# A change to a kernel

A Trainium2 kernel in Tile. Each change is traced through the code before it is run; then its result is given, and at the end why.

## The reference

~~~python
import math
import jax, jax.numpy as jnp
from jax import lax
import numpy as np
D_MODEL = 1024
BATCH = 1
SEQ = 1024
DEPTH = 1
PLE_DIM = 256
MIX_WIDTH = D_MODEL
POOL_WIDTH = MIX_WIDTH // 2
POOL_WINDOWS = (2, 4, 8, 16)
N_POOL_GROUPS = len(POOL_WINDOWS)
POOL_GROUP = POOL_WIDTH // N_POOL_GROUPS
HEAD_DIM = 64
ATTN_WIDTH = MIX_WIDTH - POOL_WIDTH
N_Q_HEADS = ATTN_WIDTH // HEAD_DIM
N_KV_HEADS = 2
GQA_GROUP = N_Q_HEADS // N_KV_HEADS
KV_WIDTH = N_KV_HEADS * HEAD_DIM
IN_WIDTH = POOL_WIDTH + ATTN_WIDTH + 2 * KV_WIDTH
WINDOW = 128
BLOCK = 128
D_FF = 4 * D_MODEL
LN_EPS = 1e-5
DEEPNORM_ALPHA = (2 * DEPTH) ** 0.25
DEEPNORM_BETA = (8 * DEPTH) ** -0.25
NEG_INF = -1e30
kernel_name = "hymba_pool_swa_deepnorm_layer"
def layer_norm(x, g, b):
    xf = x.astype(jnp.float32)
    mu = jnp.mean(xf, axis=-1, keepdims=True)
    xc = xf - mu
    var = jnp.mean(xc * xc, axis=-1, keepdims=True)
    y = xc * lax.rsqrt(var + LN_EPS) * g.astype(jnp.float32) + b.astype(jnp.float32)
    return y.astype(x.dtype)
def alibi_slopes(n_heads):
    h = jnp.arange(1, n_heads + 1, dtype=jnp.float32)
    return jnp.exp2(-8.0 * h / n_heads)
def pool_mixer(u, w_pool, pool_scale):
    B, S, _ = u.shape
    uf = u.astype(jnp.float32)
    cs = jnp.pad(jnp.cumsum(uf, axis=1), ((0, 0), (1, 0), (0, 0)))
    t = jnp.arange(S)
    outs = []
    for g, w in enumerate(POOL_WINDOWS):
        sl = slice(g * POOL_GROUP, (g + 1) * POOL_GROUP)
        c = cs[..., sl]
        lo = jnp.maximum(t + 1 - w, 0)
        win_sum = c[:, 1:] - c[:, lo]
        count = (t + 1 - lo).astype(jnp.float32)[None, :, None]
        outs.append(win_sum / count - uf[..., sl])
    d = jnp.stack(outs, axis=2).astype(u.dtype)
    y = jnp.einsum('bsgc,gcd->bsgd', d, w_pool).reshape(B, S, POOL_WIDTH)
    return y * pool_scale
def sliding_window_attention(q, k, v, sinks):
    B, S = q.shape[:2]
    nb = S // BLOCK
    qb = q.reshape(B, nb, BLOCK, N_KV_HEADS, GQA_GROUP, HEAD_DIM)
    def band(a):
        ab = a.reshape(B, nb, BLOCK, N_KV_HEADS, HEAD_DIM)
        prev = jnp.pad(ab, ((0, 0), (1, 0), (0, 0), (0, 0), (0, 0)))[:, :-1]
        return jnp.concatenate([prev, ab], axis=2)
    kb, vb = band(k), band(v)
    scale = 1.0 / math.sqrt(HEAD_DIM)
    scores = jnp.einsum('bnqkgd,bnjkd->bnkgqj', qb, kb).astype(jnp.float32) * scale
    qi = jnp.arange(BLOCK)
    kj = jnp.arange(2 * BLOCK)
    dist = (qi[:, None] + BLOCK - kj[None, :])
    in_band = (dist >= 0) & (dist < WINDOW)
    key_pos = jnp.arange(nb)[:, None] * BLOCK - BLOCK + kj[None, :]
    mask = in_band[None] & (key_pos >= 0)[:, None, :]
    slopes = alibi_slopes(N_Q_HEADS).reshape(N_KV_HEADS, GQA_GROUP)
    bias = -slopes[:, :, None, None] * dist.astype(jnp.float32)[None, None]
    scores = jnp.where(mask[None, :, None, None], scores + bias[None, None], NEG_INF)
    sink = sinks.astype(jnp.float32).reshape(1, 1, N_KV_HEADS, GQA_GROUP, 1, 1)
    m = jnp.maximum(jnp.max(scores, axis=-1, keepdims=True), sink)
    e = jnp.exp(scores - m)
    denom = jnp.sum(e, axis=-1, keepdims=True) + jnp.exp(sink - m)
    probs = (e / denom).astype(v.dtype)
    out = jnp.einsum('bnkgqj,bnjkd->bnqkgd', probs, vb)
    return out.reshape(B, S, ATTN_WIDTH)
def setup_inputs(seed: int = 0) -> dict:
    key = jax.random.key(seed)
    ks = jax.random.split(key, 16)
    f32 = jnp.float32
    def nrm(k, shape, std):
        return jax.random.normal(k, shape, f32) * std
    return {
        "x": nrm(ks[0], (BATCH, SEQ, D_MODEL), 1.0),
        "p": nrm(ks[1], (DEPTH, BATCH, SEQ, PLE_DIM), 1.0),
        "w_in": nrm(ks[2], (DEPTH, D_MODEL, IN_WIDTH), D_MODEL ** -0.5),
        "w_pool": nrm(ks[3], (DEPTH, N_POOL_GROUPS, POOL_GROUP, POOL_GROUP), POOL_GROUP ** -0.5),
        "pool_scale": 1.0 + nrm(ks[4], (DEPTH, POOL_WIDTH), 0.1),
        "attn_sinks": nrm(ks[5], (DEPTH, N_Q_HEADS), 0.5),
        "w_out": nrm(ks[6], (DEPTH, MIX_WIDTH, D_MODEL), MIX_WIDTH ** -0.5 * DEEPNORM_BETA),
        "ln1_g": 1.0 + nrm(ks[7], (DEPTH, D_MODEL), 0.05),
        "ln1_b": nrm(ks[8], (DEPTH, D_MODEL), 0.02),
        "w_ff1": nrm(ks[9], (DEPTH, D_MODEL, D_FF), D_MODEL ** -0.5),
        "w_ff2": nrm(ks[10], (DEPTH, D_FF, D_MODEL), D_FF ** -0.5 * DEEPNORM_BETA),
        "ln2_g": 1.0 + nrm(ks[11], (DEPTH, D_MODEL), 0.05),
        "ln2_b": nrm(ks[12], (DEPTH, D_MODEL), 0.02),
        "w_ple": nrm(ks[13], (DEPTH, PLE_DIM, D_MODEL), PLE_DIM ** -0.5),
        "w_ple_gate": nrm(ks[14], (DEPTH, D_MODEL, D_MODEL), D_MODEL ** -0.5),
        "b_ple_gate": nrm(ks[15], (DEPTH, D_MODEL), 0.02),
    }
def reference(x, p, w_in, w_pool, pool_scale, attn_sinks, w_out, ln1_g, ln1_b,
              w_ff1, w_ff2, ln2_g, ln2_b, w_ple, w_ple_gate, b_ple_gate):
    B, S, _ = x.shape
    h = x
    for i in range(DEPTH):
        z = h @ w_in[i]
        u_pool = z[..., :POOL_WIDTH]
        q = z[..., POOL_WIDTH:POOL_WIDTH + ATTN_WIDTH].reshape(B, S, N_Q_HEADS, HEAD_DIM)
        k = z[..., POOL_WIDTH + ATTN_WIDTH:POOL_WIDTH + ATTN_WIDTH + KV_WIDTH].reshape(B, S, N_KV_HEADS, HEAD_DIM)
        v = z[..., POOL_WIDTH + ATTN_WIDTH + KV_WIDTH:].reshape(B, S, N_KV_HEADS, HEAD_DIM)
        y_pool = pool_mixer(u_pool, w_pool[i], pool_scale[i])
        y_attn = sliding_window_attention(q, k, v, attn_sinks[i])
        mix = jnp.concatenate([y_pool, y_attn], axis=-1) @ w_out[i]
        h = layer_norm(DEEPNORM_ALPHA * h + mix, ln1_g[i], ln1_b[i])
        ff = jnp.square(jax.nn.relu(h @ w_ff1[i])) @ w_ff2[i]
        h = layer_norm(DEEPNORM_ALPHA * h + ff, ln2_g[i], ln2_b[i])
        gate = jax.nn.sigmoid(h @ w_ple_gate[i] + b_ple_gate[i])
        h = h + gate * (p[i] @ w_ple[i])
    return h
_drawn_inputs = setup_inputs
def setup_inputs(seed=0):
    import zlib
    import numpy as np
    out = dict(_drawn_inputs(seed))
    spreads = {}
    factors = {'attn_sinks': 8.0, 'ln1_b': 3.163, 'ln2_b': 3.22, 'b_ple_gate': 8.0}
    for name, (base, spread) in spreads.items():
        noise = np.random.default_rng([zlib.crc32(name.encode()), seed]).standard_normal(out[name].shape)
        drawn = base * np.exp(spread * noise) if base else spread * noise
        out[name] = __import__('jax').numpy.asarray(drawn.astype(out[name].dtype))
    for name, factor in factors.items():
        out[name] = (out[name] * factor).astype(out[name].dtype)
    return out
~~~

## The kernel

This version passes the check below.

~~~python
import concourse.bass as bass
import concourse.tile as tile
from concourse import mybir
from concourse.masks import make_identity
from concourse._compat import with_exitstack
from contextlib import ExitStack
F32 = mybir.dt.float32
F32R = mybir.dt.float32r
AF = mybir.ActivationFunctionType
ALU = mybir.AluOpType
P = 128
D = 1024
S = 1024
HALF = 512
NT = S // P
NK = D // P
DFF = 4096
NPAIR = DFF // P // 2
NQUAD = NPAIR // 2
NH = 8
HD = 64
LN_EPS = 1e-5
ALPHA = 2.0 ** 0.25
WINDOWS = (2, 4, 8, 16)
PAD = 16
SLOPES = [2.0 ** -(h + 1) for h in range(NH)]
FIRST = ((3, 0, 1), (0, 0, 2), (1, 0, 2), (2, 0, 2), (3, 1, 2), (0, 2, 4), (1, 2, 4), (3, 2, 4), (2, 2, 4), (0, 4, 8), (3, 4, 6), (1, 4, 8), (2, 4, 8), (3, 6, 8))
PRODUCTS = {
    1: (((0, 0, 1), (1, 1, 1)), ((0, 0, 1), (1, 1, 1)), ((0, 0, 1), (1, 1, 1))),
    2: (((1, 0, 1), (1, 1, 1)), ((0, 0, 1),), ((1, 0, 1), (1, 1, -1))),
    3: (((0, 0, 1),), ((0, 1, 1), (1, 1, -1)), ((0, 1, 1),)),
    4: (((1, 1, 1),), ((1, 0, 1), (0, 0, -1)), ((1, 0, 1),)),
    5: (((0, 0, 1), (0, 1, 1)), ((1, 1, 1),), ((0, 0, -1), (0, 1, 1))),
    6: (((1, 0, 1), (0, 0, -1)), ((0, 0, 1), (0, 1, 1)), ((1, 1, 1),)),
    7: (((0, 1, 1), (1, 1, -1)), ((1, 0, 1), (1, 1, 1)), ((0, 0, 1),)),
}
SEQUENCE = (1, 5, 4, 3, 7, 6, 2)
MERGE = {7: 4, 6: 3}
QORDER = (6, 7, 0, 1, 2, 3, 4, 5)
NKEEP = 2
STEPS = {
    "a11": ("11", "A", False),
    "s2": ("T2", "B", False),
    "s3": ("T3", "Y", False),
    "s1": ("T1", "Z", False),
    "a12": ("21", "A", True),
    "s4": ("22", "Z", True),
    "a22": ("T4", "Y", True),
}
BLOCK = {"a11": 0, "a12": 1, "a21": 2, "a22": 3}
NPRE = 8
PLAIN = 4
HALVES = (slice(0, HALF), slice(HALF, D))
NLAST = NPAIR - 4
AHEAD = 4
@with_exitstack
def layer(ctx, tc, xT, x, pT, w_in, w_pool, pscale, sinks, w_out, ln1, w1, w2, ln2, w_ple, w_gate, bgate, bias, rcount, out):
    nc = tc.nc
    PSUM = bass.MemoryType.PSUM
    cp = ctx.enter_context(tc.tile_pool(name="cp", bufs=1))
    sb = ctx.enter_context(tc.tile_pool(name="sb", bufs=1))
    uid = [0]
    def nm(s):
        uid[0] += 1
        return f"{s}_{uid[0]}"
    def big(shape, dt=F32R):
        return sb.tile(shape, dt, tag="c", bufs=6, name=nm("c"))
    def wt(shape, dt=F32R):
        return sb.tile(shape, dt, tag="w", bufs=2, name=nm("w"))
    def nat(shape, dt=F32):
        return sb.tile(shape, dt, tag="n", bufs=8, name=nm("n"))
    def stage(shape):
        return sb.tile(shape, F32, tag="st", bufs=2, name=nm("st"))
    def small(shape):
        return cp.tile(shape, F32, tag="sm", bufs=10, name=nm("sm"))
    def high(dst, src, scale=None):
        if scale is None:
            nc.scalar.copy(out=dst, in_=src)
        else:
            nc.scalar.mul(out=dst, in_=src, mul=scale)
    def low(eng, dst, src, hi):
        return eng.tensor_tensor(out=dst, in0=src, in1=hi.bitcast(F32), op=ALU.subtract)
    def load_split(dst_h, dst_l, src, shape, eng, st=None, queue=None):
        st = stage(shape) if st is None else st
        load = (queue or nc.sync).dma_start(out=st, in_=src)
        high(dst_h, st)
        low(eng, dst_l, st, dst_h)
        return load
    def mm3(o, ah, al, bh, bl, first, last, more=False):
        nc.tensor.matmul(o, ah, bh, start=first, stop=False, skip_group_check=more)
        nc.tensor.matmul(o, ah, bl, start=False, stop=False, skip_group_check=more)
        nc.tensor.matmul(o, al, bh, start=False, stop=last, skip_group_check=more)
    def add(o, a, b, op=ALU.add):
        nc.vector.tensor_tensor(out=o, in0=a, in1=b, op=op)
    ident = cp.tile([P, P], F32, name="ident")
    make_identity(nc, ident)
    mhalf = cp.tile([P, 1], F32, name="mhalf")
    nc.vector.memset(mhalf, -0.5)
    small([P, 16])
    cp.tile([P, 56], F32, name="pad0")
    nat([P, D])
    stage([P, D])
    wt([P, 2, NK, P])
    h_dram = [tc.dram_tile([P, D], F32, name=f"hd{n}") for n in range(NT)]
    t_dram = [tc.dram_tile([P, 4, 2 * P], F32, name=f"td{n}") for n in range(2 * NT)]
    s_dram = [tc.dram_tile([P, 2, HALF], F32, name=f"sd{q}") for q in range(NQUAD - NKEEP)]
    g_dram = {t: [tc.dram_tile([P, 2, HALF], F32, name=f"g{t}{i}") for i in range(2)] for t in ("T1", "T2", "T3", "T4")}
    f_dram = [tc.dram_tile([P, 2, 2, 2, HALF], F32, name=f"fd{q}") for q in range(NQUAD - NKEEP)]
    pa_ctx = ExitStack()
    pa = pa_ctx.enter_context(tc.tile_pool(name="pa", bufs=1))
    ps_ctx = ExitStack()
    ps = ps_ctx.enter_context(tc.tile_pool(name="ps", bufs=1, space=PSUM))
    def keep(shape, dt=F32R):
        return pa.tile(shape, dt, tag="k", bufs=3, name=nm("k"))
    def tmp(shape, dt=F32):
        return pa.tile(shape, dt, tag="tmp", bufs=1, name=nm("tmp"))
    def row(shape, dt=F32):
        return pa.tile(shape, dt, tag="h", bufs=6, name=nm("h"))
    wp = pa.tile([P, 2, 4, P], F32R, name="wp")
    tmp([P, 2, HALF])
    row([P, PAD + HALF])
    halo = pa.tile([P, 4, PAD], F32, name="halo")
    sink_sb = pa.tile([P, NH], F32, name="sink_sb")
    psc = pa.tile([P, 4], F32, name="psc")
    rc = pa.tile([P, PAD], F32, name="rc")
    nd = pa.tile([P, 2 * P], F32, name="nd")
    pa.tile([P, HALF], F32, tag="yl", bufs=1, name=nm("yl"))
    pa.tile([P, 64], F32, name="pad")
    keep([P, 2, 2, HALF])
    pa.tile([P, 2, 4, P], F32R, tag="pp", bufs=2, name=nm("pp"))
    def acc_ps():
        return ps.tile([P, HALF], F32, tag="mm", bufs=3, name=nm("mm"))
    def tr_ps():
        return ps.tile([P, 4, P], F32, tag="pt", bufs=2, name=nm("pt"))
    xs = [[big([P, 2, 4, HALF]) for _ in range(2)] for _ in range(2)]
    def load_x(t):
        for kp in range(4):
            d = xs[t][kp // 2][:, :, (kp % 2) * 2 : (kp % 2) * 2 + 2, :]
            load_split(d[:, 0], d[:, 1], xT[t, kp], None, nc.vector, nat([P, 2, HALF]))
    def z_mm(o, w, t, k):
        xk = xs[t][k // 4]
        mm3(o, w[:, 0, k, :], w[:, 1, k, :], xk[:, 0, k % 4, :], xk[:, 1, k % 4, :], k == 0, k == NK - 1)
    loads = []
    def z_tile(c, t, home=None):
        w = (home or wt)([P, 2, NK, P])
        loads.append(load_split(w[:, 0], w[:, 1], w_in[c], [P, NK, P], nc.vector))
        o = acc_ps()
        for k in range(NK):
            z_mm(o, w, t, k)
        return o
    def z_first():
        w = [wt([P, 2, NK, P]) for _ in range(2)] + [big([P, 2, NK, P])]
        raw = [stage([P, NK, P]) for _ in range(2)]
        xr = [nat([P, 2, HALF]) for _ in range(4)]
        raw.append(nat([P, NK, P]))
        def w_part(c, a, b):
            load_split(w[c][:, 0, a:b], w[c][:, 1, a:b], w_in[c, :, a:b], None, nc.vector, raw[c][:, a:b], nc.scalar if a == 0 else None)
        def x_part(a, b):
            d = xs[0][a // 4][:, :, a % 4 : a % 4 + b - a, :]
            load_split(d[:, 0], d[:, 1], xT[0, a // 2, :, a % 2 : a % 2 + b - a, :], None, nc.vector, xr[a // 2][:, a % 2 : a % 2 + b - a])
        for c, a, b in FIRST:
            if c < 3:
                w_part(c, a, b)
            else:
                x_part(a, b)
        os = [acc_ps() for _ in range(3)]
        for k in range(NK - 2):
            for c in range(3):
                z_mm(os[c], w[c], 0, k)
        for c in range(3):
            for k in range(NK - 2, NK):
                z_mm(os[c], w[c], 0, k)
        return os
    KH = [None] * 2
    def keys(t, o):
        KH[t] = keep([P, 2, 2, HALF])
        for g in range(2):
            r = slice(g * HD, (g + 1) * HD)
            high(KH[t][0:HD, 0, g, :], o[r, :])
            high(KH[t][HD:P, 0, g, :], o[r, :])
            low(nc.vector, KH[t][0:HD, 1, g, :], o[r, :], KH[t][0:HD, 0, g, :])
            low(nc.vector, KH[t][HD:P, 1, g, :], o[r, :], KH[t][HD:P, 0, g, :])
    VV = [None]
    def values(t, o):
        if t == 0:
            VV[0] = keep([P, NT, 2, 2, HD])
        vt = row([P, HALF])
        copied = nc.scalar.copy(out=vt, in_=o)
        pv = tr_ps()
        for b in range(4):
            nc.tensor.transpose(pv[:, b, :], vt[:, b * P : (b + 1) * P], ident)
        v4 = pv.rearrange("p b (g d) -> p b g d", g=2)
        dst = VV[0][:, 4 * t : 4 * t + 4]
        for g in range(2):
            high(dst[:, :, g, 0, :], v4[:, :, g, :])
            low(nc.vector, dst[:, :, g, 1, :], v4[:, :, g, :], dst[:, :, g, 0, :])
        return copied
    QQ = [[None] * 4 for _ in range(2)]
    def queries(t, half):
        for j in (2 * half, 2 * half + 1):
            o = first[2] if t == j == 0 else z_tile(2 + j, t, big if t == 0 and j == 1 else None)
            q = nat([P, 2, HALF], F32R)
            QQ[t][j] = q
            for i in range(2):
                r = slice(i * HD, (i + 1) * HD)
                sc = HD ** -0.5 / SLOPES[2 * j + i]
                high(q[0:HD, i, :], o[r, :], sc)
                nc.vector.scalar_tensor_tensor(
                    out=q[HD:P, i, :], in0=o[r, :], scalar=sc, in1=q[0:HD, i, :].bitcast(F32),
                    op0=ALU.mult, op1=ALU.subtract,
                )
    mixA = [None] * 2
    def attention(n):
        t, c = n // 4, (n % 4) * P
        yt = pa.tile([P, 4, P], F32, tag="y", bufs=2, name=nm("y"))
        lo = 0 if n else 1
        k0 = lo * P
        for g in range(2):
            e = pa.tile([P, 4, 2 * P + 1], F32, tag="e", bufs=2, name=nm("e"))
            st = small([P, 16])
            for j in range(2):
                s = ps.tile([P, 2, 2 * P], F32, tag="s", bufs=2, name=nm("s"))
                for i in range(2):
                    ql = QQ[t][2 * g + j][:, i, c : c + P]
                    if n % 4:
                        parts = [(slice(0, 2 * P), KH[t], c - P, 2 * P)]
                    elif n:
                        parts = [(slice(0, P), KH[t - 1], HALF - P, P), (slice(P, 2 * P), KH[t], c, P)]
                    else:
                        parts = [(slice(P, 2 * P), KH[t], c, P)]
                    for dst, kt, kk, kn in parts:
                        nc.tensor.matmul(s[:, i, dst], ql, kt[:, 0, g, kk : kk + kn], start=True, stop=False)
                        nc.tensor.matmul(s[:, i, dst], ql, kt[:, 1, g, kk : kk + kn], start=False, stop=True)
                for i in range(2):
                    h = 4 * g + 2 * j + i
                    nc.vector.tensor_tensor_reduce(
                        out=e[:, 2 * j + i, k0 : 2 * P], in0=s[:, i, k0 : 2 * P], in1=nd[:, k0 : 2 * P],
                        scale=-SLOPES[h], scalar=sink_sb[:, h : h + 1], op0=ALU.add, op1=ALU.min,
                        accum_out=st[:, 2 * j + i : 2 * j + i + 1],
                    )
            nc.gpsimd.tensor_copy(out=e[:, :, 2 * P], in_=sink_sb[:, 4 * g : 4 * g + 4])
            for i in range(4):
                nc.scalar.activation(
                    out=e[:, i, k0 : 2 * P + 1], in_=e[:, i, k0 : 2 * P + 1], func=AF.Exp,
                    bias=st[:, i : i + 1], scale=-1.0, accum_out=st[:, 8 + i : 9 + i],
                )
            nc.vector.reciprocal(out=st[:, 12:16], in_=st[:, 8:12])
            for i in range(4):
                nc.vector.tensor_scalar(
                    out=e[:, i, k0 : 2 * P], in0=e[:, i, k0 : 2 * P], scalar1=st[:, 12 + i : 13 + i], scalar2=None, op0=ALU.mult
                )
            av = ps.tile([P, HALF], F32, tag="av", bufs=1, name=nm("av"))
            for kb in range(lo, 2):
                pt = tr_ps()
                for i in range(4):
                    nc.tensor.transpose(pt[:, i, :], e[:, i, kb * P : (kb + 1) * P], ident)
                pp = pa.tile([P, 2, 4, P], F32R, tag="pp", bufs=2, name=nm("pp"))
                high(pp[:, 0], pt)
                low(nc.vector, pp[:, 1], pt, pp[:, 0])
                blk = n - 1 + kb
                nc.tensor.matmul(av, VV[0][:, blk, g], pp[:, 0], start=(kb == lo), stop=False)
                nc.tensor.matmul(av, VV[0][:, blk, g], pp[:, 1], start=False, stop=(kb == 1))
            yl = pa.tile([P, HALF], F32, tag="yl", bufs=1, name=nm("yl"))
            nc.scalar.copy(out=yl[0:HD], in_=av[HD:P, :])
            nc.vector.tensor_tensor(
                out=yt[g * HD : (g + 1) * HD].rearrange("p a b -> p (a b)"), in0=av[0:HD, :], in1=yl[0:HD], op=ALU.add
            )
        if n % 4 == 0:
            mixA[t] = big([P, 2, 4, HALF])
        m = mixA[t]
        high(m[:, 0, :, c : c + P], yt)
        low(nc.gpsimd, m[:, 1, :, c : c + P], yt, m[:, 0, :, c : c + P])
    mixP = [None] * 2
    nc.gpsimd.memset(halo, 0.0)
    steps = [(gi, t) for t in range(2) for gi in (3, 2, 1, 0)]
    ahead = []
    def pooling(n):
        for _ in range(n):
            while steps and len(ahead) < 2:
                gi, t = steps.pop(0)
                ahead.append((gi, t, z_tile(6 + gi, t)))
            pool_group(*ahead.pop(0))
    def pool_group(gi, t, o):
        win = WINDOWS[gi]
        u = row([P, PAD + HALF])
        nc.gpsimd.tensor_copy(out=u[:, 0:PAD], in_=halo[:, gi, :])
        nc.scalar.copy(out=u[:, PAD:], in_=o)
        if t == 0:
            nc.gpsimd.tensor_copy(out=halo[:, gi, :], in_=u[:, HALF : HALF + PAD])
        sums = [row([P, PAD + HALF]) for _ in range(2)]
        cur, a, side = 1, u, 0
        while cur < win:
            d0 = 2 * cur - 1
            b = sums[side]
            nc.gpsimd.tensor_tensor(out=b[:, d0:], in0=a[:, d0:], in1=a[:, d0 - cur : PAD + HALF - cur], op=ALU.add)
            a, side, cur = b, 1 - side, 2 * cur
        dd = sums[side][:, PAD:]
        nc.vector.scalar_tensor_tensor(
            out=dd, in0=a[:, PAD:], scalar=1.0 / win, in1=u[:, PAD:], op0=ALU.mult, op1=ALU.subtract
        )
        if t == 0:
            f = win - 1
            nc.gpsimd.tensor_tensor(out=dd[:, 0:f], in0=a[:, PAD : PAD + f], in1=rc[:, 0:f], op=ALU.mult)
            nc.gpsimd.tensor_tensor(out=dd[:, 0:f], in0=dd[:, 0:f], in1=u[:, PAD : PAD + f], op=ALU.subtract)
        dT = tmp([P, 2, HALF], F32R)
        high(dT[:, 0], dd)
        low(nc.vector, dT[:, 1], dd, dT[:, 0])
        y = acc_ps()
        mm3(y, wp[:, 0, gi, :], wp[:, 1, gi, :], dT[:, 0], dT[:, 1], True, True)
        if mixP[t] is None:
            mixP[t] = big([P, 2, 4, HALF])
        m = mixP[t]
        high(m[:, 0, gi, :], y, psc[:, gi : gi + 1])
        nc.vector.scalar_tensor_tensor(
            out=m[:, 1, gi, :], in0=y, scalar=psc[:, gi : gi + 1], in1=m[:, 0, gi, :].bitcast(F32),
            op0=ALU.mult, op1=ALU.subtract,
        )
    pz = tr_ps()
    for b in range(16):
        nc.tensor.transpose(pz[:, b % 4, :], ident, ident)
    first = z_first()
    keys(0, first[0])
    nc.sync.dma_start(out=sink_sb, in_=sinks.partition_broadcast(P))
    nc.vector.tensor_scalar(out=sink_sb, in0=sink_sb, scalar1=-1.0, scalar2=None, op0=ALU.mult)
    nc.sync.dma_start(out=psc, in_=pscale)
    nc.sync.dma_start(out=rc, in_=rcount.partition_broadcast(P))
    nc.sync.dma_start(out=nd, in_=bias)
    copied = values(0, first[1])
    hn = [None] * NT
    def layer_norm(y, gb, root=False):
        st = small([P, 2, 6])
        for i in range(2):
            nc.vector.bn_stats(out=st[:, i, :], in_=y[:, i * HALF : (i + 1) * HALF])
        mv = small([P, 8])
        nc.vector.bn_aggr(out=mv[:, 0:2], in_=st.rearrange("p a b -> p (a b)"))
        v, r0, e, r, m = (mv[:, i : i + 1] for i in range(2, 7))
        nc.vector.tensor_scalar(out=v, in0=mv[:, 1:2], scalar1=LN_EPS, scalar2=None, op0=ALU.add)
        if root:
            nc.vector.reciprocal(out=r0, in_=v)
            nc.scalar.activation(out=r0, in_=r0, func=AF.Sqrt)
        else:
            nc.gpsimd.tensor_tensor(out=r0, in0=v, in1=mhalf, op=ALU.pow)
        nc.vector.scalar_tensor_tensor(out=e, in0=r0, scalar=v, in1=r0, op0=ALU.mult, op1=ALU.mult)
        nc.vector.tensor_scalar(out=e, in0=e, scalar1=-0.5, scalar2=1.5, op0=ALU.mult, op1=ALU.add)
        nc.vector.tensor_tensor(out=r, in0=r0, in1=e, op=ALU.mult)
        nc.vector.tensor_scalar(out=m, in0=mv[:, 0:1], scalar1=-1.0, scalar2=None, op0=ALU.mult)
        nc.scalar.activation(out=y, in_=y, func=AF.Identity, bias=m, scale=1.0)
        nc.vector.scalar_tensor_tensor(out=y, in0=y, scalar=r, in1=gb[0], op0=ALU.mult, op1=ALU.mult)
        add(y, y, gb[1])
    def flip(y, b, t, d):
        b4 = b.rearrange("p (q k c) -> p q k c", q=4, k=NK)
        nc.vector.transpose(out=b4, in_=y.rearrange("p (k q r) -> p q k r", k=NK, q=4))
        nc.sync.dma_start(out=d, in_=b.rearrange("p (q e) -> p q e", q=4))
        for q in range(4):
            nc.sync.dma_start(
                out=t[32 * q : 32 * q + 32].rearrange("r (R e) -> r R e", R=4),
                in_=d[:, q].rearrange("(R r) e -> r R e", R=4),
            )
        return t.rearrange("p (R k c) -> p R k c", R=4, k=NK)
    def tr_av():
        return ps.tile([P, 4, P], F32, tag="av", bufs=1, name=nm("av"))
    def transposed(y, j, pt):
        for k in range(4):
            kt = 4 * j + k
            nc.tensor.transpose(pt[:, k, :], y[:, kt * P : (kt + 1) * P], ident)
        return pt
    def out_load(dst, dh, kk, st, eng):
        load_split(dst[:, 0], dst[:, 1], w_out[dh, kk], None, eng, st)
    def out_mm(o, n, k, w):
        m = (mixP if k < 4 else mixA)[n // 4]
        c = (n % 4) * P
        mm3(o, m[:, 0, k % 4, c : c + P], m[:, 1, k % 4, c : c + P], w[:, 0, k % 2, :], w[:, 1, k % 2, :], k == 0, k == NK - 1)
    def residual(n, dh, o):
        v = hn[n][:, dh * HALF : (dh + 1) * HALF]
        nc.vector.scalar_tensor_tensor(out=v, in0=v, scalar=ALPHA, in1=o, op0=ALU.mult, op1=ALU.add)
    def out_left(t, staging, eng, room=None):
        blocks = range(4 * t, 4 * t + 4)
        os = [acc_ps() for _ in range(3)]
        os.append(ps.tile([P, HALF], F32, tag="s", bufs=2, name=nm("s")))
        for k in range(NK):
            if k % 2 == 0:
                w = room[:, k // 2 - 2] if room is not None and k > 3 else wt([P, 2, 2, HALF])
                out_load(w, 0, k // 2, staging(), eng)
            for n in blocks:
                out_mm(os[n % 4], n, k, w)
        return os
    def residual_load(t):
        for n in range(4 * t, 4 * t + 4):
            hn[n] = nat([P, D])
            nc.sync.dma_start(out=hn[n], in_=x[n * P : (n + 1) * P, :])
    def residual_left(t, os):
        for n in range(4 * t, 4 * t + 4):
            residual(n, 0, os[n % 4])
    wo = []
    def out_right(n):
        o = acc_ps()
        for k in range(NK):
            out_mm(o, n, k, wo[k // 4][:, k // 2 % 2])
        residual(n, 1, o)
    queries(0, 0)
    load_x(1)
    with tc.issue_after(copied.ins):
        queries(0, 1)
    attention(0)
    queries(1, 0)
    attention(1)
    load_split(wp[:, 0], wp[:, 1], w_pool, [P, 4, P], nc.gpsimd)
    keys(1, z_tile(0, 1))
    attention(2)
    queries(1, 1)
    pooling(1)
    attention(3)
    values(1, z_tile(1, 1))
    pooling(1)
    attention(4)
    pooling(2)
    attention(5)
    pooling(2)
    attention(6)
    pooling(2)
    left = out_left(0, lambda: stage([P, 2, HALF]), nc.vector)
    with tc.issue_after(loads[-1].ins):
        residual_load(0)
    attention(7)
    residual_left(0, left)
    pa_ctx.close()
    p1 = ctx.enter_context(tc.tile_pool(name="p1", bufs=1, reuse_waits="tile"))
    def temp(shape=(P, HALF)):
        return p1.tile(list(shape), F32, tag="t", bufs=6, name=nm("t"))
    def part(shape=(P, 2, 4, P), dt=F32R):
        return p1.tile(list(shape), dt, tag="ws", bufs=6, name=nm("ws"))
    def wide(tag, shape, dt):
        return p1.tile(shape, dt, tag=tag, bufs=1, name=nm(tag))
    X = {}
    def block(name, i, c):
        return X[name][:, i, :, c * P : (c + 1) * P].bitcast(F32)
    def split_to(name, c, src, eng):
        cs = slice(c * P, (c + 1) * P)
        dh = X[name][:, 0, :, cs]
        high(dh, src)
        return low(eng, X[name][:, 1, :, cs], src, dh)
    def norm1(n):
        t, c = n // 4, n % 4
        layer_norm(hn[n], gb1)
        a = transposed(hn[n], 0, tr_ps())
        b = transposed(hn[n], 1, tr_av())
        nc.scalar.mul(out=hn[n], in_=hn[n], mul=ALPHA)
        nc.scalar.dma_start(out=h_dram[n], in_=hn[n])
        if t == 0:
            if c < 3:
                nc.scalar.copy(out=pre[:, 4 + c].rearrange("p (k t) -> p k t", k=4), in_=a)
            split_to("11", c, a, nc.vector)
            split_to("21", c, b, nc.vector)
        else:
            r12, t1, t2 = temp((P, 4, P)), temp((P, 4, P)), nat([P, 4, P])
            nc.scalar.copy(out=r12, in_=a)
            if c < 3:
                add(t1, a, pre[:, 4 + c].rearrange("p (k t) -> p k t", k=4), ALU.subtract)
            else:
                for i in range(2):
                    add(t1, t1 if i else a, block("11", i, c), ALU.subtract)
            add(t2, b, t1, ALU.subtract)
            split_to("22", c, b, nc.vector)
            add(r12, b, r12, ALU.subtract)
            split_to("T1", c, t1, nc.vector)
            split_to("T2", c, t2, nc.vector)
            diff[c] = t2, split_to("T3", c, r12, nc.vector)
    diff = {}
    def last_sum(c):
        t2 = diff[c][0]
        for i in range(2):
            add(t2, block("21", i, c), t2, ALU.add if i else ALU.subtract)
        split_to("T4", c, t2, nc.vector)
    lows = []
    def w_split(src):
        s = part()
        high(s[:, 0], src)
        lows.append(low(nc.vector, s[:, 1], src, s[:, 0]))
        return s
    def prod(o, s, name, more=False):
        xb = X[name]
        for k in range(4):
            mm3(o, s[:, 0, k, :], s[:, 1, k, :], xb[:, 0, k, :], xb[:, 1, k, :], k == 0 and not more, k == 3, more)
    def relu2(dst, src):
        nc.scalar.activation(out=dst, in_=src, func=AF.Relu)
        nc.scalar.activation(out=dst, in_=dst, func=AF.Square)
    def early(p):
        r = part(dt=F32) if p < 2 else wt([P, 2, 4, P], F32)
        nc.sync.dma_start(out=r, in_=w1[p, :, 0:2])
        s = [w_split(r[:, i]) for i in range(2)]
        o = acc_ps()
        prod(o, s[0], "11")
        nc.scalar.copy(out=pre[:, p], in_=o)
        def rest():
            prod(o, s[1], "21", True)
            v = temp()
            relu2(v, o)
            nc.gpsimd.dma_start(out=f_dram[p // 2][:, 0, 0, p % 2], in_=v)
        return rest
    for j in range(2):
        w = big([P, 2, 2, 2, HALF])
        for i in range(2):
            out_load(w[:, i], 1, 2 * j + i, stage([P, 2, HALF]), nc.vector)
        wo.append(w)
    gb1 = [stage([P, D]) for _ in range(2)]
    for j in range(2):
        nc.sync.dma_start(out=gb1[j], in_=ln1[j].partition_broadcast(P))
    for n in range(4):
        out_right(n)
    X["11"], X["21"] = (big([P, 2, 4, HALF]) for _ in range(2))
    pre = wide("pre", [P, NPRE, HALF], F32)
    os = out_left(1, lambda: nat([P, 2, HALF]), nc.vector, wide("x7", [P, 2, 2, 2, HALF], F32R))
    residual_load(1)
    for n in range(4):
        norm1(n)
    residual_left(1, os)
    for n in range(4, NT):
        out_right(n)
    X["22"] = wide("x7", [P, 2, 4, HALF], F32R)
    for name in ("T1", "T2", "T3", "T4"):
        X[name] = big([P, 2, 4, HALF])
    rest = early(0)
    for p in range(1, NPRE + 1):
        if p % 2 and p // 2 < 4:
            norm1(4 + p // 2)
        after = early(p) if p < NPRE else None
        rest()
        rest = after
    ps_ctx.close()
    pf = ctx.enter_context(tc.tile_pool(name="pf", bufs=1, space=PSUM, reuse_waits="tile"))
    def bank(shape=(P, HALF)):
        return pf.tile(list(shape), F32, tag="f", bufs=8, name=nm("f"))
    raws, sums = {}, {}
    def source(p, name):
        first = p >= NLAST and name in ("a11", "a12")
        if (p, first) not in raws:
            r = raws[p, first] = wt([P, 2 if first else 4, 4, P], F32)
            nc.sync.dma_start(out=r, in_=w1[p, :, 0:2] if first else w1[p])
        r = raws[p, first]
        if name in BLOCK:
            return r[:, BLOCK[name]]
        if name == "s2":
            sums[p] = stage([P, 2, 4, P])
            add(sums[p][:, 0], r[:, 2], r[:, 3])
            add(sums[p][:, 1], sums[p][:, 0], r[:, 0], ALU.subtract)
        elif name == "s3":
            add(r[:, 2], r[:, 0], r[:, 2], ALU.subtract)
            return r[:, 2]
        elif name == "s4":
            add(sums[p][:, 1], r[:, 1], sums[p][:, 1], ALU.subtract)
        return sums[p][:, 0 if name == "s1" else 1]
    FF = {}
    def hidden_block(p, m, n, make):
        key = (p // 2, m, n)
        if key not in FF:
            FF[key] = nat([P, 2, HALF])
        dst = FF[key][:, p % 2, :]
        make(dst)
        if p % 2 and p // 2 < NQUAD - NKEEP:
            nc.gpsimd.dma_start(out=f_dram[p // 2][:, m, n], in_=FF[key])
            if n == 1:
                made.append(key)
                if len(made) % 2 == 0:
                    late.append(lambda q=p // 2: hidden_sum(q))
    made, late, sums_a = [], [], {}
    def weight_sums(k):
        r = [part((P, 2, HALF), F32) for _ in range(2)]
        for i in range(2):
            nc.sync.dma_start(out=r[i], in_=w_gate[(4 * i + k) * P : (4 * i + k + 1) * P, :].rearrange("p (h c) -> p h c", h=2))
        add(r[0][:, 0], r[0][:, 1], r[0][:, 0], ALU.subtract)
        add(r[0][:, 1], r[1][:, 1], r[0][:, 1], ALU.subtract)
        add(r[1][:, 1], r[1][:, 1], r[0][:, 0], ALU.subtract)
        add(r[1][:, 0], r[1][:, 0], r[1][:, 1], ALU.subtract)
        for name, i, h in (("T1", 0, 0), ("T3", 0, 1), ("T2", 1, 1), ("T4", 1, 0)):
            nc.sync.dma_start(out=g_dram[name][k // 2][:, k % 2], in_=r[i][:, h])
    def hidden_sum(q):
        v = FF[q, 0, 1]
        add(v, v, FF[q, 1, 1])
        nc.gpsimd.dma_start(out=s_dram[q], in_=v)
    B, U = {}, {}
    def square_sum(u, o):
        def make(dst):
            add(dst, u, o)
            relu2(dst, dst)
        return make
    def square_sum_v(u, o):
        def make(dst):
            add(dst, u, o)
            nc.vector.scalar_tensor_tensor(out=dst, in0=dst, scalar=0.0, in1=dst, op0=ALU.max, op1=ALU.mult)
        return make
    def finish(p, name):
        if name == "a11":
            U[p, 1] = temp()
            nc.scalar.copy(out=U[p, 1], in_=B[p, "A"])
        elif name == "s2":
            U[p, 2] = temp()
            add(U[p, 2], pre[:, p] if p < NPRE else U[p, 1], B[p, "B"])
        elif name == "s3":
            U[p, 3] = temp()
            add(U[p, 3], U[p, 2], B[p, "Y"])
        elif name == "s1":
            hidden_block(p, 1, 1, square_sum(U[p, 3], B[p, "Z"]))
        elif name == "a12":
            hidden_block(p, 0, 0, lambda dst: relu2(dst, B[p, "A"]))
        elif name == "a22":
            hidden_block(p, 1, 0, square_sum(U[p, 2], B[p, "Y"]))
        else:
            hidden_block(p, 0, 1, square_sum_v(U[p, 2], B[p, "Z"]))
    firsts = ("a11", "a12")
    others = [name for name in STEPS if name not in firsts]
    order = []
    order += [(p, name) for p in range(2) for name in others[:-1]] + [(p, others[-1]) for p in range(2)]
    for p in range(2, NLAST):
        order += [(p, name) for name in STEPS if p >= NPRE or name not in firsts]
    for p in (NLAST, NLAST + 2):
        order += [(p + j, name) for name in firsts for j in range(2)]
    order += [(p, name) for p in (NLAST, NLAST + 1) for name in others]
    order += [(p, name) for name in others for p in (NLAST + 2, NLAST + 3)]
    def incoming(shape=(P, 2, HALF)):
        return part(shape, F32)
    units = [(i, q) for i in SEQUENCE for q in QORDER]
    blocks, operands = {}, {}
    def fetch(u):
        i, q = units[u]
        tb = PRODUCTS[i][1]
        first = begin[:, u] if u < 4 else incoming()
        nc.sync.dma_start(out=first, in_=w2[q, tb[0][0], tb[0][1]])
        blocks[u] = [first]
        if len(tb) == 2:
            src = w2[q, tb[1][0], tb[1][1]]
            if tb[1][2] == 1:
                nc.gpsimd.dma_start(out=first, in_=src, accum_op=ALU.add)
            else:
                second = incoming()
                nc.sync.dma_start(out=second, in_=src)
                blocks[u].append(second)
    def fetch_sum(u):
        i, q = units[u]
        if i == 2 and q < NQUAD - NKEEP:
            sums_a[u] = stage([P, 2, HALF])
            nc.sync.dma_start(out=sums_a[u], in_=s_dram[q])
    ready = {}
    for i in range(len(order) + AHEAD):
        if i == order.index((NLAST, "a11")):
            begin = wide("pre", [P, 4, 2, HALF], F32)
            for u in range(4):
                fetch(u)
        if i < len(order):
            with tc.issue_after((diff[3][1] if i == AHEAD else lows[-1]).ins):
                ready[i] = w_split(source(*order[i]))
        if i < AHEAD:
            continue
        p, name = order[i - AHEAD]
        xb, where, more = STEPS[name]
        if not more:
            B[p, where] = bank()
        prod(B[p, where], ready.pop(i - AHEAD), xb, more)
        if late and p % 2 == 0 and name == "s3":
            late.pop(0)()
        if 6 <= p < 10 and name == "s1":
            weight_sums(p - 6)
        finish(p, name)
        if i - AHEAD < 4:
            with tc.issue_after(diff[3][1].ins):
                last_sum(i - AHEAD)
    hidden = {}
    def hid(q, t, k):
        return hidden[q][:, k, t] if q in hidden else FF[q, k, t]
    SIGN = {1: ALU.add, -1: ALU.subtract}
    right = wide("x7", [P, 2, 2, 2, HALF], F32R)
    def split2(s, src):
        high(s[:, 0], src)
        lows.append(low(nc.vector, s[:, 1], src, s[:, 0]))
        return s
    def prepare(u):
        i, q = units[u]
        ta = PRODUCTS[i][0]
        a = hid(q, *ta[0][:2])
        if u in sums_a:
            a = sums_a.pop(u)
        elif len(ta) == 2:
            sa = stage([P, 2, HALF])
            add(sa, a, hid(q, *ta[1][:2]), SIGN[ta[1][2]])
            a = sa
        b = blocks[u]
        if len(b) == 2:
            add(b[0], b[0], b[1], ALU.subtract)
        operands[u] = split2(wt([P, 2, 2, HALF]), a), split2(right[:, u % 2], b[0])
    def multiply(u, banks):
        i, q = units[u]
        a, b = operands.pop(u)
        first, last, more = q == QORDER[0], q == QORDER[-1], i in MERGE
        for r in range(2):
            for c in range(4):
                cs = slice(c * P, (c + 1) * P)
                mm3(banks[c], a[:, 0, r, cs], a[:, 1, r, cs], b[:, 0, r, :], b[:, 1, r, :], first and r == 0 and not more, last and r == 1, more)
    acc = []
    def gather(i, c, bk):
        copies = {}
        for t, dh, sign in PRODUCTS[i][2]:
            n, cs = 4 * t + c, slice(dh * HALF, (dh + 1) * HALF)
            if n < len(acc):
                add(acc[n][:, cs], acc[n][:, cs], bk, SIGN[sign])
                continue
            if sign not in copies:
                copies[sign] = temp()
                high(copies[sign], bk, None if sign == 1 else -1.0)
            nc.gpsimd.dma_start(out=h_dram[n][:, cs], in_=copies[sign], accum_op=ALU.add)
    gates = {}
    def gate_load(j):
        if j == 0:
            gates["b"] = nat([P, D])
            nc.sync.dma_start(out=gates["b"], in_=bgate.partition_broadcast(P))
        w = gates[j] = big([P, 2, 2, D] if j > 3 else [P, 2, 4, HALF])
        if j > 3:
            for k in range(2):
                load_split(w[:, 0, k], w[:, 1, k], (w_ple, pT)[j - 4][k * P : (k + 1) * P, :], None, nc.vector, incoming((P, D)))
        else:
            for i in range(2):
                ks = slice(2 * i, 2 * i + 2)
                load_split(w[:, 0, ks], w[:, 1, ks], gate_rows(4 * (j % 2) + 2 * i, 2, HALVES[j // 2]), None, nc.vector, incoming())
    def gate_rows(k, n, cs):
        return w_gate[k * P : (k + n) * P, cs].rearrange("(k p) c -> p k c", p=P)
    flipped = {}
    def gate_flip(n):
        flipped[n] = flip(acc[n], nat([P, D]), nat([P, D]), t_dram[NT + n])
    def gate_in(n):
        h2 = [part((P, NK, P)) for _ in range(2)]
        dh, dl = (h.rearrange("p k (R c) -> p R k c", R=4) for h in h2)
        src = flipped.pop(n)
        high(dh, src)
        low(nc.vector, dl, src, dh)
        return h2
    def norm2(n):
        layer_norm(acc[n], gb2, n < 4)
    def residual_back(count):
        for n in range(len(acc), len(acc) + count):
            acc.append(nat([P, D]))
            nc.sync.dma_start(out=acc[n], in_=h_dram[n])
    prepare(0)
    banks_of, pending = {}, []
    for u, (i, q) in enumerate(units):
        k = QORDER.index(q)
        if u < NQUAD - NKEEP:
            hidden[u] = big([P, 2, 2, 2, HALF], F32)
            nc.sync.dma_start(out=hidden[u], in_=f_dram[u])
        if u == 4:
            quarter = wide("pre", [P, 4, D], F32)
            for n in range(4):
                acc.append(quarter[:, n])
                nc.sync.dma_start(out=acc[n], in_=h_dram[n])
        if i == 5 and k == 2:
            residual_back(2)
        if 4 <= u + 3 < len(units):
            fetch(u + 3)
        if u + 2 < len(units):
            fetch_sum(u + 2)
        if u + 1 < len(units):
            prepare(u + 1)
        if k == 0:
            banks_of[i] = banks_of[MERGE[i]] if i in MERGE else [bank() for _ in range(4)]
        if i == 2 and k == 7:
            h2s = [gate_in(0)]
            gate_flip(1)
        multiply(u, banks_of[i])
        if i != 2 or k >= 5:
            for _ in range(2 if i == 2 else 1):
                if pending:
                    with tc.issue_after(lows[-1].ins):
                        pending.pop(0)()
        if k == 7:
            pending += [lambda c=c, i=i: gather(i, c, banks_of[i][c]) for c in range(4)]
        if i == 6:
            if k == 0:
                gb2 = [incoming((P, D)) for _ in range(2)]
                for j in range(2):
                    nc.sync.dma_start(out=gb2[j], in_=ln2[j].partition_broadcast(P))
            if k in (3, 6):
                norm2(k // 3 - 1)
        if i == 2:
            if k in (1, 4):
                norm2(2 + k // 3)
            if k == 2:
                residual_back(2)
            if k >= 2:
                gate_load(k - 2)
            if k == 4:
                gate_flip(0)
    for piece in pending:
        piece()
    b3, wl, pTs = gates["b"], gates[4], gates[5]
    W = {"11": gates[0], "21": gates[1], "12": gates[2], "22": gates[3]}
    def ple(n, cs):
        o = bank()[:, 0 : cs.stop - cs.start]
        for k in range(2):
            pk = pTs[:, :, k, n * P : (n + 1) * P]
            mm3(o, pk[:, 0], pk[:, 1], wl[:, 0, k, cs], wl[:, 1, k, cs], k == 0, k == 1)
        return o
    def close(n, cs, sg, pl):
        nc.scalar.activation(out=sg, in_=sg, func=AF.Sigmoid)
        nc.vector.tensor_tensor(out=sg, in0=sg, in1=pl, op=ALU.mult)
        nc.vector.tensor_tensor(out=sg, in0=sg, in1=acc[n][:, cs], op=ALU.add)
        nc.sync.dma_start(out=out[n * P : (n + 1) * P, cs], in_=sg)
    def gate(h2, i):
        o = bank()
        for k in range(NK):
            w = W["12"[k // 4] + "12"[i]]
            mm3(o, h2[0][:, k, :], h2[1][:, k, :], w[:, 0, k % 4], w[:, 1, k % 4], k == 0, k == NK - 1)
        return o
    def plain(n):
        h2 = h2s[n]
        def result(i, gt, pl):
            sg = temp()
            add(sg, b3[:, HALVES[i]], gt)
            close(n, HALVES[i], sg, pl)
        if n == 0:
            gts = [gate(h2, i) for i in range(2)]
            for i in range(2):
                result(i, gts[i], ple(n, HALVES[i]))
        else:
            for i in (0, 1) if n < PLAIN - 1 else (1, 0):
                pl = ple(n, HALVES[i])
                result(i, gate(h2, i), pl)
    def split_k(name, ks, src):
        dst = W[name]
        if isinstance(dst, list):
            dst, ks = dst[ks.start // 2], slice(ks.start % 2, ks.start % 2 + ks.stop - ks.start)
        high(dst[:, 0, ks], src)
        low(nc.vector, dst[:, 1, ks], src, dst[:, 0, ks])
    def sum_load(name, i, st=None):
        r = incoming()
        nc.sync.dma_start(out=r, in_=g_dram[name][i])
        split_k(name, slice(2 * i, 2 * i + 2), r)
    def turned(f, i):
        return f[:, :, 4 * i : 4 * i + 4, :]
    def token_sums(n):
        f = [flipped.pop(n), flipped.pop(n + 1)]
        s = part((P, 2, HALF), F32).rearrange("p s (R k c) -> p s R k c", R=4, k=4)
        s1, s2, s3 = s[:, 0], s[:, 1], turned(f[1], 0)
        add(s1, turned(f[1], 0), turned(f[1], 1))
        add(s2, s1, turned(f[0], 0), ALU.subtract)
        add(s3, turned(f[0], 0), turned(f[1], 0), ALU.subtract)
        return f, s1, s2, s3
    def tokens(src):
        s = part()
        d = s.rearrange("p h k (R c) -> p h R k c", R=4)
        high(d[:, 0], src)
        low(nc.vector, d[:, 1], src, d[:, 0])
        return s
    def gate_prod(o, s, name, more=False, cs=slice(0, HALF)):
        o = o[:, 0 : cs.stop - cs.start]
        for k in range(4):
            w, j = (W[name], k) if not isinstance(W[name], list) else (W[name][k // 2], k % 2)
            mm3(o, s[:, 0, k, :], s[:, 1, k, :], w[:, 0, j, cs], w[:, 1, j, cs], k == 0 and not more, k == 3, more)
    def pair(n):
        f, s1, s2, s3 = sums_of.pop(n)
        left, right_ = HALVES
        parts = 2 if n == NT - 2 else 1
        pieces = [slice(i * HALF // parts, (i + 1) * HALF // parts) for i in range(parts)]
        a = tokens(turned(f[0], 0))
        b = tokens(s2)
        A, u, ur, u4 = bank(), temp(), temp(), temp()
        gate_prod(A, a, "11")
        nc.scalar.copy(out=u, in_=A)
        c = tokens(s1)
        Bk = bank()
        gate_prod(Bk, b, "T2")
        add(u, u, Bk)
        add(ur, u, b3[:, right_])
        add(u, u, b3[:, left])
        d = tokens(turned(f[0], 1))
        add(s2, turned(f[0], 1), s2, ALU.subtract)
        Z = bank()
        gate_prod(Z, c, "T1")
        add(u4, ur, Z)
        if n == PLAIN:
            W["T3"] = big([P, 2, 4, HALF])
            for i in range(2):
                sum_load("T3", i)
        e = tokens(s3)
        p11 = ple(n, left)
        gate_prod(A, d, "21", True)
        v = temp()
        add(v, b3[:, left], A)
        close(n, left, v, p11)
        if n == PLAIN:
            W["T4"] = wide("pre", [P, 2, 4, HALF], F32R)
            for i in range(2):
                sum_load("T4", i)
        g = tokens(s2)
        Y = [bank() for _ in pieces]
        for y, cs in zip(Y, pieces):
            gate_prod(y, e, "T3", False, cs)
        p22 = ple(n + 1, right_)
        for y, cs in zip(Y, pieces):
            add(u4[:, cs], u4[:, cs], y[:, 0 : cs.stop - cs.start])
        close(n + 1, right_, u4, p22)
        h = tokens(turned(f[1], 1))
        p12 = ple(n, right_)
        gate_prod(Z, g, "22", True)
        add(ur, ur, Z)
        close(n, right_, ur, p12)
        for y, cs in zip(Y, pieces):
            p21 = ple(n + 1, cs) if cs.stop < HALF or n < NT - 2 else None
            gate_prod(y, h, "T4", True, cs)
            add(u[:, cs], u[:, cs], y[:, 0 : cs.stop - cs.start])
            close(n + 1, cs, u[:, cs], p21 if p21 is not None else ple(n + 1, cs))
    sums_of = {}
    for n in range(4, NT):
        norm2(n)
    for n in range(PLAIN):
        if n + 1 < PLAIN:
            h2s.append(gate_in(n + 1))
        if n + 2 < NT:
            gate_flip(n + 2)
        plain(n)
        if n == 2:
            W["T2"] = [wt([P, 2, 2, HALF]) for _ in range(2)]
            W["T1"] = wide("x7", [P, 2, 4, HALF], F32R)
            for name in ("T2", "T1"):
                for i in range(2):
                    sum_load(name, i)
    sums_of[PLAIN] = token_sums(PLAIN)
    for n in range(PLAIN, NT, 2):
        if n + 2 < NT:
            for i in range(2):
                gate_flip(n + 2 + i)
        pair(n)
        if n + 2 < NT:
            sums_of[n + 2] = token_sums(n + 2)
_NAMES = ["xT", "x", "pT", "w_in", "w_pool", "pscale", "sinks", "w_out", "ln1", "w1", "w2", "ln2", "w_ple", "w_gate", "bgate", "bias", "rcount"]
def _layout(x, p, w_in, w_pool, pool_scale, attn_sinks, w_out, ln1_g, ln1_b, w_ff1, w_ff2, ln2_g, ln2_b, w_ple, w_ple_gate, b_ple_gate):
    import numpy as np
    x, p, w_in, w_pool, w_out, w_ff1, w_ff2, w_ple, w_ple_gate = (np.asarray(a) for a in (x, p, w_in, w_pool, w_out, w_ff1, w_ff2, w_ple, w_ple_gate))
    xT = x[0].T.reshape(4, 2, P, 2, HALF).transpose(3, 0, 2, 1, 4)
    win = w_in[0].reshape(NK, P, 10, P).transpose(2, 1, 0, 3)[[8, 9, 4, 5, 6, 7, 0, 1, 2, 3]]
    wpool = w_pool[0].transpose(1, 0, 2)
    psc = np.asarray(pool_scale)[0].reshape(4, P).T
    rows = np.concatenate([np.arange(512)] + [512 + h * HD + np.arange(HD) for i in range(4) for h in (i, 4 + i)])
    wo = w_out[0][rows].reshape(4, 2, P, 2, HALF).transpose(3, 0, 2, 1, 4)
    w1 = w_ff1[0].reshape(2, 4, P, NPAIR, 2, P).transpose(3, 2, 4, 0, 1, 5).reshape(NPAIR, P, 4, 4, P)
    w2 = w_ff2[0].reshape(NQUAD, 2, 2, P, 2, HALF).transpose(0, 2, 4, 3, 1, 5)
    dist = np.arange(P)[:, None] + P - np.arange(2 * P)[None, :]
    band = (dist >= 0) & (dist < P)
    bias = np.where(band, -dist, -1e33).astype(np.float32)
    rcount = (1.0 / np.arange(1, PAD + 1)).astype(np.float32)
    return {
        "xT": xT, "x": x[0], "pT": p[0, 0].T, "w_in": win, "w_pool": wpool, "pscale": psc, "sinks": np.asarray(attn_sinks)[0],
        "w_out": wo, "ln1": np.stack([np.asarray(ln1_g)[0], np.asarray(ln1_b)[0]]), "w1": w1, "w2": w2,
        "ln2": np.stack([np.asarray(ln2_g)[0], np.asarray(ln2_b)[0]]), "w_ple": w_ple[0], "w_gate": w_ple_gate[0],
        "bgate": np.asarray(b_ple_gate)[0], "bias": bias, "rcount": rcount,
    }
def kernel(**inputs):
    import numpy as np
    import concourse.bacc as bacc
    from concourse.bass_utils import run_bass_kernel_spmd
    nc = bacc.Bacc("TRN2", target_bir_lowering=False, num_devices=1, dynamic_dma_scratch_size=1024)
    arrays, args = {}, []
    laid = _layout(**inputs)
    for name in _NAMES:
        a = np.ascontiguousarray(laid[name])
        arrays[f"in_{name}"] = a
        args.append(nc.dram_tensor(f"in_{name}", a.shape, mybir.dt.from_np(a.dtype), kind="ExternalInput").ap())
    out = nc.dram_tensor("out_0", (S, D), F32, kind="ExternalOutput").ap()
    with tile.TileContext(nc, schedule_with_timeline_sim=True) as tc:
        layer(tc, *args, out)
    r = run_bass_kernel_spmd(nc, [arrays], core_ids=[0])
    return r.results[0]["out_0"].reshape(1, S, D)
~~~

## The check

Each version is built for the chip and then run in the instruction-level simulator with its race detector on. The run must end, and the outputs must be finite and agree with the reference within bounds. A version can fail by a data race, a semaphore race, a deadlock, NaN or inf, wrong values, a read of memory that it has not written, or a refusal by the build. The simulator fills memory that was never written with NaN and refuses most reads of bytes that still belong to an earlier tile. Tile gives a tile its slot at its first write; tiles of one tag take their slots in the order in which the code first writes them, while other ready work may be reordered; a deadlock over slots is found when the kernel is built.

## Change 1, to the kernel above

~~~diff
--- before.py
+++ after.py
@@ -350,9 +350,9 @@
     def flip(y, b, t, d):
         b4 = b.rearrange("p (q k c) -> p q k c", q=4, k=NK)
         nc.vector.transpose(out=b4, in_=y.rearrange("p (k q r) -> p q k r", k=NK, q=4))
-        nc.sync.dma_start(out=d, in_=b.rearrange("p (q e) -> p q e", q=4))
+        nc.gpsimd.dma_start(out=d, in_=b.rearrange("p (q e) -> p q e", q=4))
         for q in range(4):
-            nc.sync.dma_start(
+            nc.gpsimd.dma_start(
                 out=t[32 * q : 32 * q + 32].rearrange("r (R e) -> r R e", R=4),
                 in_=d[:, q].rearrange("(R r) e -> r R e", R=4),
             )
@@ -563,10 +563,12 @@
                 if len(made) % 2 == 0:
                     late.append(lambda q=p // 2: hidden_sum(q))
     made, late, sums_a = [], [], {}
-    def weight_sums(k):
+    def weight_rows(k):
         r = [part((P, 2, HALF), F32) for _ in range(2)]
         for i in range(2):
             nc.sync.dma_start(out=r[i], in_=w_gate[(4 * i + k) * P : (4 * i + k + 1) * P, :].rearrange("p (h c) -> p h c", h=2))
+        return r
+    def weight_sums(k, r):
         add(r[0][:, 0], r[0][:, 1], r[0][:, 0], ALU.subtract)
         add(r[0][:, 1], r[1][:, 1], r[0][:, 1], ALU.subtract)
         add(r[1][:, 1], r[1][:, 1], r[0][:, 0], ALU.subtract)
@@ -655,10 +657,12 @@
         if not more:
             B[p, where] = bank()
         prod(B[p, where], ready.pop(i - AHEAD), xb, more)
-        if late and p % 2 == 0 and name == "s3":
+        if late and p % 2 == 0 and name == "a12":
             late.pop(0)()
-        if 6 <= p < 10 and name == "s1":
-            weight_sums(p - 6)
+        if 6 <= p < 10 and name == "s2":
+            rows = weight_rows(p - 6)
+        if 6 <= p < 10 and name == "a22":
+            weight_sums(p - 6, rows)
         finish(p, name)
         if i - AHEAD < 4:
             with tc.issue_after(diff[3][1].ins):
~~~

### Trace

1. The hunks in order.
   - `flip`: the store of `b` into `t_dram[NT + n]` and the four loads back into `t` move from `nc.sync` to `nc.gpsimd`. Shapes and tiles are unchanged.
   - `weight_sums` is divided. `weight_rows(k)` takes two `part` tiles (tag "ws", 6 slots) and loads `w_gate` rows. `weight_sums(k, r)` does the adds and the four stores into `g_dram`.
   - The `late` pop moves from step `"s3"` to step `"a12"` of even `p`. It affects `FF` tiles (tag "n", 8 slots) and `s_dram`.
   - Row loads go to step `"s2"` and row sums to step `"a22"`, for p = 6 to 9.

2. `flip`. Are DMAs from the GpSimd queue legal here? They are plain copies of F32 between SBUF and DRAM, with no PSUM and no transpose flag. Each load destination takes its partitions from dim 0 (`t[32 * q : 32 * q + 32]`, then `r R e`). Is the reload ordered behind the store? The Trainium skill's DMA page says that neither a queue nor an engine orders a DMA that reads what an earlier one wrote; a completion semaphore does. Both touch the tile `t_dram[NT + n]`, so Tile sees the read after write and emits that wait. A load has 32 x 4 runs of 256 elements, or 128 runs, the same number as `f_dram[p // 2][:, m, n]` against `FF[key]` by partitions. `nc.vector.transpose` precedes the store through the tile `b`, also tracked. The hunk closes on these dependencies.

3. Row buffers. With DFF = 4096, NPAIR = 16, NQUAD = 8 and NLAST = 12. `firsts` is a11, a12; `others` is s2, s3, s1, s4, a22. For p = 6 and 7 (below NPRE = 8) the order holds only `others`; for p = 8 and 9 it holds all seven names. Both `"s2"` and `"a22"` exist for each of the four, in that order and without another p between them, so `rows` is always set by the same p.

4. Can holding two "ws" slots for four or five iterations deadlock? Let j be the index of s2. At i = j + 4 the splits j to j + 4 occupy at most five slots. r0 takes the sixth, and r1 waits for `prod` of j, whose weights are already written. Then j + 1 to j + 4 and the two rows fill six. Split j + 5 needs `prod(j + 1)` to finish, and so on up to split j + 8, which needs `prod(j + 4)`. Each such product reads a split already placed, and none reads a later split. The four remaining slots keep rotating; the rows are freed by adds that need no other "ws" tile. For p = 8 the hold is five iterations, with the same argument. The `issue_after` edges chain each split only behind the preceding `low` on VectorE. No cycle appears: a slowdown at most.

5. The `late` pop. Entries are made by
   `if n == 1: made.append(key)` and `if len(made) % 2 == 0: late.append(...)`, for odd p with `p // 2 < NQUAD - NKEEP`, that is q = 0 to 5. The n == 1 blocks come at s1 (key (q, 1, 1)) and s4 (key (q, 0, 1)). So one entry is appended at s4 of p = 1, 3, 5, 7, 9 and 11: six entries.

6. How many pops occur? The new condition is `late and p % 2 == 0 and name == "a12"`. For p = 0 and 1 `order` takes only `others`. For p in 2 to 11 the filter is `if p >= NPRE or name not in firsts`, so p = 2, 4 and 6 have no a12. An even-p a12 exists at p = 8 and 10, and in the lists built for p = 12 and p = 14: four steps. Under the old condition s3 existed at p = 2, 4, 6, 8, 10 and 12, giving six pops.

7. By hand: at p = 8, a12, `late` holds q0 to q3 (p = 7 is done) and q0 is popped. p = 10: q4 has been added by p = 9, and q1 is popped. p = 12: q5 has been added by p = 11, and q2 is popped. p = 14: q3 is popped. q4 and q5 remain in `late`. Does anything empty it later? After the loop only `pending` is emptied (`for piece in pending: piece()`); `late` is not mentioned again. `hidden_sum(4)` and `hidden_sum(5)` are never called.

8. Who reads the missing results? `hidden_sum` is the only writer of `s_dram[q]`: `nc.gpsimd.dma_start(out=s_dram[q], in_=v)`. The list has NQUAD - NKEEP = 6 tiles. `fetch_sum` runs for every u + 2; for `i == 2 and q < NQUAD - NKEEP` it executes `nc.sync.dma_start(out=sums_a[u], in_=s_dram[q])`. `SEQUENCE` ends with 2, and QORDER = (6, 7, 0, 1, 2, 3, 4, 5), so q = 4 and 5 are among its units. Those two DMAs read DRAM tiles that no instruction wrote. `prepare` would then use the bytes directly (`a = sums_a.pop(u)`), as the left operand of product 2, which reaches h through `gather`. No path avoids the read.

9. Does a slot deadlock in tag "n" come before this? For q < 4 the (0, 0) block is made by `early`, so each quad has three `FF` tiles; (1, 0) is freed after its store, while the two n == 1 tiles now wait for their sum. Pairs of q0, q1 and q2 hold six slots. At p = 6, s1 and s4 take the last two for q3, and a22 asks for FF[3, 1, 0] with eight held. The sum of q0 stands later in the code, at p = 8. Must it wait? Its add needs only FF[0, 0, 1] and FF[0, 1, 1], both finished; its store needs only `s_dram[0]`. Neither takes a slot or carries an `issue_after` edge. It is ready work that the scheduler may bring forward, which frees the pair.

10. The same holds for the sums of q1, q2 and q3 when q4, q5 and the kept q6 and q7 (eight tiles) ask for slots. The `FF` tiles of q4 and q5 have no sum reading them any more, so they are free after their `f_dram` stores. A deadlock is therefore possible only if the scheduler does not reach that far ahead in the code; no dependency forces it.

11. `weight_sums` stores: all four k are still written into `g_dram`, by p = 6 to 9, before `sum_load` reads them as tracked tiles. Closed.

12. Ranking. The read of `s_dram[4]` and `s_dram[5]` without any writer is certain on every schedule, and is visible already when the reads are traced. Should the read be let through, the NaN fill would spread into the second-half tokens. The "n" slot stall is a possible rival found at build. The expected first failure is a read of memory that was never written.

Verdict before the run: it reads memory that it has not written, or goes out of bounds (chance of passing: 3 in 100).

### Result

The version produced NaN or inf.

~~~text
NonfiniteError: sd4_103 has 131072 nan elements, 100%
~~~

## Trying a fix

Steps 6 to 8 found it: only four even p have an "a12" step, so hidden_sum(4) and hidden_sum(5) never run. The message's sd4_103 is s_dram[4], whose 128 x 2 x 512 = 131072 elements are all unwritten. The repair restores pops at p = 2, 4 and 6.

~~~diff
--- before.py
+++ after.py
@@ -658,5 +658,5 @@
             B[p, where] = bank()
         prod(B[p, where], ready.pop(i - AHEAD), xb, more)
-        if late and p % 2 == 0 and name == "a12":
+        if late and p % 2 == 0 and name == ("a12" if p >= NPRE else "s1"):
             late.pop(0)()
         if 6 <= p < 10 and name == "s2":
~~~

Pops at s1 of p = 2, 4, 6 and a12 of p = 8, 10, 12 run all six sums, each after its entry exists. Each early pop precedes finish, so before FF[q, 1, 1] of the next quad takes a slot; q5 is summed before any q6 tile. The remaining risk is what the first fault hid: the reloads of flip on the GpSimd queue. Chance of passing: 83 in 100.

The patched version passed the check.

The pass confirms that all six sums are written before they are read; the patched version was not run on a chip. The patch cures the fault and adds no ordering. It keeps the pop at `"a12"` where even p has that step and gives up nothing else of the change: at p = 2, 4 and 6 the pop stands at `"s1"`, still later than `"s3"`. The moved DMAs and the split row loads passed together with it.

## Why change 1 failed

The rule comes from the code: every deferred call needs a pop before its result is read, since nothing empties `late` after the loop. The lines were protected before by `"s3"`, which is in `others` and so in `order` for every p; `"a12"` is in `firsts`, left out below `NPRE`.

By the code, a chip would be harmed too: product 2 would take whatever bytes lie in the two unwritten DRAM tiles in place of the hidden sums and spoil tokens of the second half. Not run.

The trace in hindsight. The forecast was right about the event: unwritten `s_dram` tiles are read. The check reported it as NaN in the tile, the form that step 12 mentions as following from the fill. Steps 6 to 8 decided it, and they hold.

Steps 9 and 10 left a slot deadlock in tag "n" open, resting on how far the scheduler reaches. The failing version got past its build, so the build found no such cycle. The patched version places the first sum at p = 2 again, so that doubt does not carry over. The DMAs moved to `nc.gpsimd` and the two row slots of steps 2 and 4 stay in the patched version, which passed. Step 4 is inexact in saying that adds free the rows: the last uses of `r[0]` and `r[1]` are the stores into `g_dram` after the adds. Those stores need no "ws" slot either, so its conclusion stands.

To carry over. When the trigger that empties a deferred-work list moves to another loop step, count the entries pushed and the trigger's hits over the real iteration list, including iterations that leave that step out, and check that nothing remains before the results are read.
